# Transformer encoder block: two attention branches, gates, output projection and feed-forward network

A Trainium2 kernel in Tile, and a series of changes to it. Each change is traced through the code, then its result is given.

The normalised input is turned by TensorE into `hT_hi` and `hT_lo`, a float32r value and its remainder, and each projection sums three matmul terms over them. Branch B runs in units through PSUM banks of `psum1`. Branch A then loops over `AH * NT` tiles and calls `fill` to interleave the gate products of `gate_steps`. Those products follow a seven-product block scheme: `order_g` lists the steps, `turn_into` overwrites quarters of `hT_hi` and `hT_lo` with token differences kept in `t_d`, and partial sums wait in `u_d`. Tile orders accesses and grants slots, while `issue_after` and `queue_behind` add issue-order edges.

## The inputs

The reference program's inputs, by name, type and shape:

~~~text
x: float32 [1, 1024, 1024]
meta_tokens: float32 [16, 1024]
norm_mix: float32 [1, 1024]
w_in: float32 [1, 1024, 4352]
lambda_q1: float32 [1, 64]
lambda_k1: float32 [1, 64]
lambda_q2: float32 [1, 64]
lambda_k2: float32 [1, 64]
subln_gain: float32 [1, 128]
sink_logits: float32 [1, 8]
w_branch_a: float32 [1, 512, 1024]
w_branch_b: float32 [1, 512, 1024]
w_out: float32 [1, 1024, 1024]
norm_ffn: float32 [1, 1024]
w_ff_gate: float32 [1, 1024, 2816]
w_ff_up: float32 [1, 1024, 2816]
w_ff_down: float32 [1, 2816, 1024]
norm_final: float32 [1024]
~~~

## The kernel

This version passes the check below. Parts that the changes do not touch are left out, as marked.

~~~python
from contextlib import ExitStack
from itertools import chain
import concourse.bass as bass
import concourse.tile as tile
from concourse import mybir
from concourse.masks import make_identity
from concourse._compat import with_exitstack
F32 = mybir.dt.float32
F32R = mybir.dt.float32r
BF16 = mybir.dt.bfloat16
I32 = mybir.dt.int32
AF = mybir.ActivationFunctionType
ALU = mybir.AluOpType
AX = mybir.AxisListType
PSUM = bass.MemoryType.PSUM
DRAM = bass.MemoryType.DRAM
P = 128
S = 1024
D = 1024
NM = 16
L = S + NM
DC = D // P
L_ROW = 1088
NT = S // P
HD = 64
AH = 4
BH = 8
BG = 2
FF = 2816
NF = FF // P
EPS = 1e-6
LAMBDA_INIT = 0.2
FAR = 1e32
SC = 3
N_WAIT = 3
PP2 = 2
COMBINE_POOL = (0, 1, 2, 3)
SLOTS = "ssgsggntssgsggntgnt", "ssggsggntssgsggntgnt", "ssgsgntssgsgntgnt"
SLOTS_LAST = "ggggntgntnt"
S_BUFS = (2, 2)
AT_BUFS = 2
G_BUFS = 3
ROOM = 16
HOLD = 22
GT_BUFS = 4
WB_BUFS = 3
G_HEAD = 6
G_FIRST = 8
QK_BUFS = 3
W_BUFS = 2
X_BUFS = 2
T_LAG = 1
V_AT = 2
E_STEPS = 1
QA_FIRST = 6
OP_BUFS = 8
RING_RAW = 5
PAD = 96
P_BUFS = 10
S_TMP = 2
C_BUFS = 16
STAGGER = 3
LAST_V = 6
NJ = NF // 2
SCHED = dict(schedule_with_timeline_sim=True)
C_QA, C_KA, C_VA, C_QB, C_KB, C_VB, C_GA, C_GB = 0, 512, 1024, 1536, 2048, 2176, 2304, 3328
@with_exitstack
def encoder_block(ctx: ExitStack, tc: tile.TileContext, x, meta, norm_mix, w_in, lq1, lk1, lq2, lk2,
# ... lines 69 to 74 left out
    def f32(ap):
        return ap.bitcast(F32)
    def pool(name, side="left", space=None, bufs=1):
        kw = {} if space is None else {"space": space}
        if space is not DRAM:
            kw["reuse_waits"] = "tile"
        cm = tc.tile_pool(name=name, bufs=bufs, side=side, **kw)
        p = cm.__enter__()
        return p, lambda: cm.__exit__(None, None, None)
# ... lines 84 to 86 left out
    def bank(p, tag, name, bufs):
        return p.tile([P, 512], F32, tag=tag, name=name, bufs=bufs)
    qa_d = [dram.tile([2, P, S], F32, name=f"qa_d{h}") for h in range(AH)]
    ka_d = [dram.tile([2, 192, L], F32, name=f"ka_d{h}") for h in range(AH)]
    qb_d = dram.tile([P, 4, 512], F32, name="qb_d")
    va_d = [dram.tile([P, 2, 9, P], F32, name=f"va_d{h}") for h in range(AH)]
    g_d = [dram.tile([P, S], F32, name=f"g_d{i}") for i in range(16)]
    t_d = [dram.tile([P, 2, 4, 512], F32, name=f"t_d{i}") for i in range(4)]
    u_d = [dram.tile([P, 512], F32, name=f"u_d{i}") for i in range(9)]
    ya_d = [dram.tile([P, S], F32, name=f"ya_d{h}") for h in range(4)]
    yb_d = [dram.tile([2 * P, S], F32, name=f"yb_d{h}") for h in range(2)]
    ident = const.tile([P, P], F32, name="ident")
    make_identity(nc, ident)
    ones = const.tile([P, 1], F32, name="ones")
    nc.gpsimd.memset(ones, 1.0)
    neg_half = const.tile([P, 4], F32, name="neg_half")
    const.tile([P, ROOM], F32, name="room")
    nc.gpsimd.memset(neg_half, -0.5)
    def split(hi, lo, src, lo_eng):
        high = nc.scalar.activation(hi, src, AF.Copy)
        lo_eng.tensor_tensor(lo, src, f32(hi), ALU.subtract)
        return high
    def rstd_of(ss, n, parts, name):
        r = small.tile([P, 1], F32, tag="rstd", name=name)
        nc.gpsimd.tensor_scalar(r[:parts], ss, 1.0 / n, EPS, ALU.mult, ALU.add)
        nc.gpsimd.tensor_tensor(r[:parts], r[:parts], neg_half[:parts, 0:1], ALU.pow)
        return r
    def row(p, src, n, name):
        t = p.tile([P, n], F32, name=name, bufs=1)
        nc.sync.dma_start(t, src.broadcast_to([P, n]))
        return t
    squares, normals = [], []
    def normed(p, src, parts, gain, name, tag="xn", bufs=2, on_pool=False):
        xn = p.tile([P, D], F32, tag=tag, name=f"xn_{name}", bufs=bufs)
        ss = small.tile([P, 1], F32, tag="ss", name=f"ss_{name}")
# ... lines 122 to 133 left out
        return xn
    def transposed(pp, xn, parts, hi, lo, at, name):
        highs = []
        for b in range(2):
            pt = pp(f"ptn_{name}_{b}").rearrange("p (c t) -> p c t", c=4)
            for c in range(4):
                k = 4 * b + c
                turned = nc.tensor.transpose(pt[:, c, :parts], xn[:parts, k * P:(k + 1) * P], ident[:parts, :parts])
            h = hi[:, 4 * b:4 * b + 4, at:at + parts]
            highs.append(nc.scalar.activation(h, pt[:, :, :parts], AF.Copy))
            low = nc.vector.tensor_tensor(lo[:, 4 * b:4 * b + 4, at:at + parts], pt[:, :, :parts], f32(h), ALU.subtract)
        return highs, low, turned
    acon, close_acon = pool("acon", "right")
    hpool, close_hpool = pool("hpool", "right")
    wpool, close_wpool = pool("wpool", "right")
    stage, close_stage = pool("stage", "right")
    psumg, close_psumg = pool("psumg", space=PSUM)
    psum1, close_psum1 = pool("psum1", space=PSUM)
    turn_pp = [0]
    def pp_bank(name):
        i = turn_pp[0] % 3
        turn_pp[0] += 1
        return bank(psum1, "pp", name, 1) if i == 2 else bank(psumg, f"pp{i}", name, 1)
    hT_hi = hpool.tile([P, DC, L_ROW], F32R, name="hT_hi")
    hT_lo = hpool.tile([P, DC, L_ROW], F32R, name="hT_lo")
    Q_CHUNKS = [(0, 512), (512, 512)]
    A_CHUNKS = [(0, 352), (352, 352), (704, 336)]
    KB_CHUNKS = [(0, 256), (256, 256), (512, 256), (768, 272)]
    QB_CHUNKS = [(0, 256), (256, 256), (512, 256), (768, 256)]
    K_CHUNKS = [(0, 384), (384, 384), (768, 272)]
    queue = []
    raw_w = {}
    def preload(col):
        w = raw_w[col] = wpool.tile([P, DC, P], F32, tag="w", name=f"w_c{col}", bufs=2)
        nc.sync.dma_start(w, w_in[:, col:col + P].rearrange("(c p) n -> p c n", p=P))
    def prep(col, name, p=None, lo_eng=None):
# ... lines 170 to 173 left out
        wh = p.tile([P, DC, P], F32R, tag="wh", name=f"wh_{name}", bufs=bufs)
        wl = p.tile([P, DC, P], F32R, tag="wl", name=f"wl_{name}", bufs=bufs)
# ... lines 176 to 182 left out
    def ensure(n):
        while order and len(prepped) < n:
            col = order.pop(0)
            prepped[col] = prep(col, f"c{col}", lo_eng=nc.vector if col == C_QB else None)
    turning_v = []
    def project_steps(col, chunks, name, evac, hi_first=False):
        wh, wl = prepped.pop(col)
        terms = [(wh, hT_hi), (wh, hT_lo), (wl, hT_hi)]
# ... lines 191 to 202 left out
    def project_slowly(col, chunks, name, evac):
        ensure(1)
        for i, last in enumerate(project_steps(col, chunks, name, evac)):
            if i % DC == V_AT and turning_v:
                next(turning_v[0], None)
            yield last
        ensure(W_BUFS - 1)
    def project(col, chunks, name, evac):
        for _ in project_slowly(col, chunks, name, evac):
            pass
    def evac_split(scale, consume):
        def run(ps, at, n):
            st = stage.tile([P, 2, 512], F32R, tag="qk", name="qk_stage", bufs=QK_BUFS)
# ... lines 216 to 224 left out
    def project_v(col, name, evac, copies=2, turn_bank=None):
        vt = bpool.tile([P, S + P], F32, tag="vt", name=f"vt_{name}", bufs=1)
# ... lines 227 to 241 left out
    def flush_v():
        for g in turning_v:
            for _ in g:
                pass
    kvpool, close_kvpool = pool("kvpool")
    for m in (1, 0):
        kvpool.tile([P, S], F32R, tag=f"q{m}", name=f"q{m}_room")
        kvpool.tile([P, 2, L], F32R, tag=f"k{m}", name=f"k{m}_room")
    bpool, close_bpool = pool("bpool")
    kb = [kvpool.tile([P, 2, NT, 144], F32R, tag="v", name="kb0"), bpool.tile([P, 2, NT, 144], F32R, name="kb1")]
    vb = [bpool.tile([P, 9, P], F32R, name=f"vb{g}") for g in range(BG)]
    mds = [bpool.tile([P, P], F32, name=f"bmd{i}") for i in range(2)]
    tms = [bpool.tile([P, 4, P], F32R, name=f"btm{i}") for i in range(2)]
    for i in range(2):
        nc.gpsimd.memset(f32(tms[i]), 0.0)
    columns = bpool.tile([P, 64], F32, name="columns")
# ... lines 258 to 274 left out
    def vb_evac(pt, k0, nb, kp):
        for g in range(BG):
            src = pt[:, :, 64 * g:64 * g + 64]
            hi = vb[g][:kp, k0:k0 + nb, 0:64]
            lo = vb[g][:kp, k0:k0 + nb, 64:128]
            nc.scalar.activation(hi, src, AF.Copy)
            nc.vector.tensor_tensor(lo, src, f32(hi), ALU.subtract)
    HALF = (slice(0, 512), slice(512, S))
    def tokens_mixed():
        for c in range(4):
            x = kvpool.tile([P, 4, 512], F32, tag="k0", name=f"tmix_{c}")
            x11, x12, x21, x22 = (x[:, i] for i in range(4))
            def whole(i):
                at = slice(2 * i, 2 * i + 2)
                src = [f32(h)[:, 4 * i + c, 0:S].rearrange("p (a n) -> p a n", a=2) for h in (hT_hi, hT_lo)]
                nc.gpsimd.tensor_tensor(x[:, at], src[0], src[1], ALU.add)
            def kept(k, t):
                st = kvpool.tile([P, 2, 512], F32R, tag=("q1", "q0")[k % 2], name=f"tst{k}_{c}")
                split(st[:, 0], st[:, 1], t, nc.gpsimd)
                nc.sync.dma_start(t_d[k][:, :, c, :], f32(st))
            whole(0)
            nc.gpsimd.tensor_tensor(x11, x12, x11, ALU.subtract)
            kept(0, x11)
            yield
            whole(1)
            nc.gpsimd.tensor_tensor(x12, x22, x12, ALU.subtract)
            kept(1, x12)
            yield
            nc.gpsimd.tensor_tensor(x22, x22, x11, ALU.subtract)
            kept(2, x22)
            yield
            nc.gpsimd.tensor_tensor(x21, x21, x22, ALU.subtract)
            kept(3, x21)
            yield
    mixing = tokens_mixed()
    scaled = []
    last_unit, quarters = [], []
    def queue_behind(late, first):
        for product in late:
            tc.add_manual_dep(product.ins, first.ins.name,
                              mybir.DependencyInfo(mybir.DependencyClass.NoSync, mybir.DependencyReason.DATA),
                              reason="queue_behind")
    def new_qb(g, half):
        p, tag = (bpool, "qb1") if half else (kvpool, "k1")
        return p.tile([P, 4, 512], F32R, tag=tag, name=f"qb{g}_{half}", bufs=1)
    def qb_steps(g, qb, jj):
        j = 2 * g + jj
        def consume(st, at, n):
            for par in range(2):
                for hl in range(2):
                    to = f32(qb[at // 512]) if at // 512 in qb else qb_d
                    nc.sync.dma_start(to[64 * hl:64 * hl + 64, 2 * jj + par, at % 512:at % 512 + n],
                                      st[64 * par:64 * par + 64, hl, :n])
        return project_steps(C_QB + j * P, QB_CHUNKS if j < 2 else Q_CHUNKS, f"qb{j}", evac_split(qbs[:, j:j + 1], consume),
                             hi_first=j < 2)
    def project_qb(g, qb):
        for jj in range(2):
            ensure(1)
            for _ in qb_steps(g, qb, jj):
                pass
            ensure(W_BUFS - 1)
    def attend_b(g, t, qb):
# ... lines 337 to 339 left out
        W = nb * 144
        j0 = b0 - t + 1
        tb = tbx[:, j0:j0 + nb, :].rearrange("p j k -> p (j k)")
        st = bpool.tile([P, 4, 432], F32, tag="bs", name=f"bs_{nm}", bufs=2)
        mn = small.tile([P, 4], F32, tag="bmn", name=f"bmn_{nm}")
        dn = small.tile([P, 4], F32, tag="bdn", name=f"bdn_{nm}")
        es = small.tile([P, 4], F32, tag="bes", name=f"bes_{nm}")
# ... lines 347 to 355 left out
        for r in range(4):
            nc.scalar.activation(st[:, r, :W], st[:, r, :W], AF.Exp, bias=mn[:, r:r + 1], scale=-1.0,
                                 accum_out=dn[:, r:r + 1])
        nc.scalar.activation(es, es, AF.Exp)
        nc.vector.tensor_tensor(dn, dn, es, ALU.add)
        nc.vector.reciprocal(dn, dn)
        for r in range(4):
            scaled.append(nc.gpsimd.tensor_scalar(st[:, r, :W], st[:, r, :W], dn[:, r:r + 1], 1.0, ALU.mult, ALU.mult))
        md = mds[t % 2]
        own = (t - b0) * 144 + P
        nc.gpsimd.tensor_copy(md.rearrange("p (r a k) -> p r a k", r=4, a=2),
                              st[:, :, own:own + NM].unsqueeze(2).broadcast_to([P, 4, 2, NM]))
        def finish():
            py = bank(psum1, "by", f"bpy_{nm}", 1)
            for k in [8, *range(b0, b1)]:
                o = (k - b0) * 144
                pt = bank(psum1, "bt", f"bpt_{nm}_{k}", 2).rearrange("p (r t) -> p r t", r=4)
                steps = last_unit if (g, t) == (BG - 1, NT - 1) else []
                steps.append([])
                if k == 8:
                    steps[-1].append(nc.tensor.transpose(pt[:, 0, :], md, ident))
                    steps.append([])
                    tm = tms[t % 2]
                    hi = bpool.tile([P, P], F32R, tag="bmh", name=f"bmh_{nm}", bufs=1)
                    nc.scalar.activation(hi, pt[:, 0, :], AF.Copy, scale=of_hi)
                    for r in range(4):
                        at = slice(32 * r, 32 * r + 32)
                        nc.vector.scalar_tensor_tensor(tm[at, r], pt[at, 0, :], of_x[at], f32(hi[at]), ALU.mult, ALU.subtract)
                    steps[-1].append(nc.tensor.matmul(py, vb[g][:, 8, :], tm.rearrange("p r t -> p (r t)"), start=True, stop=False))
                    continue
                for r in range(4):
                    steps[-1].append(nc.tensor.transpose(pt[:, r, :], st[:, r, o:o + P], ident))
                steps.append([])
                tr = bpool.tile([P, 2, 4, P], F32R, tag="btr", name=f"btr_{nm}_{k}", bufs=4)
                nc.scalar.activation(tr[:, 0], pt, AF.Copy)
                nc.vector.tensor_tensor(tr[:, 1], pt, f32(tr[:, 0]), ALU.subtract)
                for hl in range(2):
                    steps[-1].append(nc.tensor.matmul(py, vb[g][:, k, :], tr[:, hl].rearrange("p r t -> p (r t)"),
                                                      start=False, stop=(k == b1 - 1 and hl == 1)))
            y1 = bpool.tile([64, 512], F32, tag="by1", name=f"by1_{nm}", bufs=2)
            nc.scalar.copy(y1, py[64:128])
            nc.vector.tensor_tensor(y1, py[0:64], y1, ALU.add)
            nc.sync.dma_start(yb_d[g][:, t * P:(t + 1) * P].rearrange("(r d) t -> d r t", r=4),
                              y1.rearrange("d (r t) -> d r t", r=4))
        return finish
    qb = {half: new_qb(0, half) for half in range(2)}
    qbs = acon.tile([P, 4], F32, name="qbs")
# ... lines 403 to 405 left out
    gmix = bpool.tile([P, D], F32, tag="bys", name="gmix", bufs=1)
    xts, xns, done, early = {}, {}, [], []
    def load_x(t, behind=None):
        xts[t] = bpool.tile([P, D], F32, tag="btr", name=f"x_{t}", bufs=4)
        to, src = (xts[t], x[t * P:(t + 1) * P, :]) if t < NT else (xts[t][:NM], meta)
        if behind is None:
            nc.sync.dma_start(to, src)
# ... lines 413 to 415 left out
    def norm_x(t, gain=None):
        parts = P if t < NT else NM
        i = len(done)
        done.append(t)
        tag, bufs = ("vt", 1) if i % 3 == 2 else ("bs", 2)
        xns[t] = normed(bpool, xts.pop(t)[:parts], parts, gain or gmix, f"a{t}", tag=tag, bufs=bufs)
    def turn_x(t):
        parts = P if t < NT else NM
        return transposed(lambda name: bank(psum1, ("bt", "bs")[t % 2], name, 2), xns.pop(t), parts, hT_hi, hT_lo, t * P, f"a{t}")
# ... lines 425 to 434 left out
    zeros = bpool.tile([P, 512], BF16, tag="by1", name="zeros", bufs=2)
# ... lines 436 to 438 left out
    rows = bpool.tile([DC, P], F32, tag="by1", name="gain_rows", bufs=2)
# ... lines 440 to 458 left out
    w_q1 = bpool.tile([P, D], F32, tag="btr", name="w_q1", bufs=4).rearrange("p (c n) -> p c n", n=P)
# ... lines 460 to 474 left out
    q1_h, q1_l = (kvpool.tile([P, DC, P], F32R, tag=tag, name=f"w{tag}") for tag in ("q1", "q0"))
# ... lines 476 to 485 left out
    p_q1 = qb_steps(0, qb, 1)
    def behind(steps, others):
        for i in range(DC):
            with tc.issue_after(others[i // 5].ins):
                product = next(steps)
            yield product
# ... lines 492 to 528 left out
    dist = acon.tile([P, 1920], F32, name="dist")
    tbx = bpool.tile([P, 448], F32, name="tbx")[:, 0:432].rearrange("p (j k) -> p j k", j=3)
    acon.tile([P, 48], F32, name="acon_pad")
    hold = tc.issue_after(low.ins)
    hold.__enter__()
    for i in range(2):
        cols = slice(960 * i, 960 * i + 960)
        it = bpool.tile([P, 960], I32, tag="btr", name=f"it{i}", bufs=4)
        nc.gpsimd.iota(it, [[-1, 960]], base=896 - 960 * i, channel_multiplier=1)
        nc.vector.tensor_copy(dist[:, cols], it)
        neg = bpool.tile([P, 960], F32, tag="btr", name=f"neg{i}", bufs=4)
        nc.vector.tensor_scalar(neg, dist[:, cols], -1.0, None, ALU.mult)
        nc.vector.tensor_tensor(dist[:, cols], dist[:, cols], neg, ALU.max)
    far = bpool.tile([P, 384], F32, tag="btr", name="far", bufs=4)
# ... lines 543 to 549 left out
    far_a = acon.tile([P, 1], F32, name="far_a")
    nc.gpsimd.memset(far_a, 3e38)
    gsub = acon.tile([P, 1], F32, name="gsub")
# ... lines 553 to 556 left out
    sinkb = acon.tile([P, BH], F32, name="sinkb")
    with tc.issue_after(highs[-1].ins):
        nc.scalar.dma_start(sinkb, sink.broadcast_to([P, BH]))
    nsink = acon.tile([P, BH], F32, name="nsink")
    with tc.issue_after(bound.ins):
        nc.vector.tensor_scalar(nsink, sinkb, -1.0, None, ALU.mult)
    neglam = acon.tile([P, 1], F32, name="neglam")
    lam_in = bpool.tile([P, 4, HD], F32, tag="by1", name="lam_in", bufs=2)
# ... lines 565 to 567 left out
    lam_p = bpool.tile([P, 2, HD], F32, tag="bys", name="lam_p", bufs=1)
    nc.vector.tensor_tensor(lam_p, lam_in[:, 0::2, :], lam_in[:, 1::2, :], ALU.mult)
    lam_s = acon.tile([P, 2], F32, name="lam_s")
# ... lines 571 to 576 left out
    def project_qa(h):
        def q_consume(st, at, n):
            for m in range(2):
                nc.sync.dma_start(qa_d[h][m, :, at:at + n].rearrange("(a d) t -> d a t", a=2),
                                  st[64 * m:64 * m + 64, :, :n])
        return project_slowly(C_QA + h * P, Q_CHUNKS, f"qa{h}", evac_split(-(2.0 ** (2 * h - 1)), q_consume))
    def project_kva(h):
        def k_consume(st, at, n):
            for m in range(2):
                nc.sync.dma_start(ka_d[h][m, 0:P, at:at + n].rearrange("(a d) t -> d a t", a=2),
                                  st[64 * m:64 * m + 64, :, :n])
                nc.sync.dma_start(ka_d[h][m, P:192, at:at + n], st[64 * m:64 * m + 64, 0, :n])
        def va_evac(pt, k0, nb, kp):
            vs = stage.tile([P, 2, 4, P], F32R, tag="qk", name="va_stage", bufs=QK_BUFS)
            hi, lo = vs[:kp, 0, :nb, :], vs[:kp, 1, :nb, :]
            nc.scalar.activation(hi, pt, AF.Copy)
            nc.vector.tensor_tensor(lo, pt, f32(hi), ALU.subtract)
            nc.sync.dma_start(va_d[h][:kp, :, k0:k0 + nb, :], f32(vs)[:kp, :, :nb, :])
        project_v(C_VA + h * P, f"va{h}", va_evac)
        project(C_KA + h * P, K_CHUNKS, f"ka{h}", evac_split(None, k_consume))
    def units_b(g, qb, tiles, pending):
        for t in tiles:
# ... lines 599 to 605 left out
            if len(pending) > 1:
                with tc.high_priority():
                    pending.pop(0)()
    def all_of(steps):
        for _ in steps:
            pass
# ... lines 612 to 637 left out
    def branch_w(p, o, src, nme, raw=None, low=None, tag="wh"):
        w = (raw_tile(f"wbr{nme}_{o}")[:, 0:512] if raw is None else raw).rearrange("p (c n) -> p c n", n=P)
        if raw is None:
            nc.sync.dma_start(w, src[:, o * P:(o + 1) * P].rearrange("(c p) n -> p c n", p=P))
        wh = p.tile([P, 2, 4, P], F32R, tag=tag, name=f"wbh{nme}_{o}", bufs=WB_BUFS)
        split(wh[:, 0], wh[:, 1], w, low or nc.gpsimd)
        return wh
    def branch_mm(ps, w, src, tk):
        for j in range(4):
            for n, (a, b) in enumerate(((0, 0), (0, 1), (1, 0))):
                nc.tensor.matmul(ps, w[:, a, j, :], src(j, b, tk),
                                 start=(j == 0 and n == 0), stop=(j == 3 and n == 2))
    close_stage()
    gstage, close_stage = pool("gstage", "right")
    gwork, close_gwork = pool("gwork", "right")
    apool, close_apool = pool("apool")
    psum2, close_psum2 = pool("psum2", space=PSUM)
    for tag, bufs in (("acc", 1), ("sc", SC)):
        bank(psum2, tag, f"{tag}_room", bufs)
    G_COLS = [C_GB + 2 * k * P for k in range(4)] + [C_GA + 2 * k * P for k in range(4)] + [C_QA + 2 * P]
    Q_PAIR = 8
    N_SPLIT = 2
    first_g = [(0, 1), (1, 1), (0, 2), (1, 2)]
    for k in (2, 3, 4, 5, 6, Q_PAIR):
        first_g += [(k, 1), (k, 6), (k, 2)] + ([(0, 6)] if k == 6 else [])
    first_g += [(7, 1), (7, 2), (7, 6), (1, 6)]
    second_g = [Q_PAIR, *range(8)]
    behind_g = dict(zip(second_g, second_g[1:]))
    order_g = first_g + [(k, p) for k in second_g for p in (5, 3, 7, 4)]
    n_first = len(first_g)
    uses_g = []
    for n, (k, p) in enumerate(order_g):
        if n >= n_first:
            uses_g.append([("s", k, 1), ("s", k, 0)] if p == 5 else [])
        else:
            uses_g.append({1: [("f", k, 0)], 2: [], 6: [("f", k, 1)] if k >= N_SPLIT else [("m", k, 0), ("m", k, 1)]}[p])
    loads_g = [u for us in uses_g for u in us]
    raw_g, ops_g, n_loaded, n_freed, n_made = {}, {}, [0], [0], [0]
    def load_g():
        while n_loaded[0] < min(len(loads_g), n_freed[0] + 4):
            kind, k, i = key = loads_g[n_loaded[0]]
            p, tag = ((wpool, "w"), (gwork, "w2"))[n_loaded[0] // 2 % 2]
            n_loaded[0] += 1
            col = G_COLS[k] + i * P
            w = raw_g[key] = p.tile([P, DC, P], F32, tag=tag, name=f"wg_{kind}{k}_{i}", bufs=2)
            with ExitStack() as after:
                if n_loaded[0] > 4:
                    after.enter_context(tc.issue_after(keys_a[0].ins))
                raws_g.append(nc.sync.dma_start(w, w_in[:, col:col + P].rearrange("(c p) n -> p c n", p=P)))
    sums_g, keys_a, raws_g, values_in, turned_t, made_g = {}, [], [], [], {}, []
    def weights_g(n):
        k, p = order_g[n]
        load_g()
        tt = nc.gpsimd.tensor_tensor
        nm = f"{k}_{p}"
        kind = "s" if n >= n_first else "m" if p == 6 and k < N_SPLIT else "f"
        wa, wb = raw_g[kind, k, 0], raw_g.get((kind, k, 1))
        a11, a12 = wa[:, 0:4], wa[:, 4:8]
        if wb is not None:
            a21, a22 = wb[:, 0:4], wb[:, 4:8]
        if p == 1:
            src = a11
        elif p == 2:
            src = a12
            n_freed[0] += 1 if k < N_SPLIT else 2 if k != 7 else 0
        elif p == 6:
            tt(a21, a21, a22, ALU.add)
            tt(a21, a21, a11, ALU.subtract)
            src = a21
            if k < N_SPLIT or k == 7:
                n_freed[0] += 2
        elif p == 5:
            src = sums_g[k] = gwork.tile([P, 4, P], F32, tag="s", name=f"s1g_{k}", bufs=1)
            tt(src, a21, a22, ALU.add)
        elif p == 7:
            tt(a21, a11, a21, ALU.subtract)
            src = a21
        elif p == 3:
            tt(a12, a12, a11, ALU.add)
            tt(a12, a12, sums_g.pop(k), ALU.subtract)
            src = a12
        else:
            src = a22
            n_freed[0] += 2
        op = ops_g[n] = wpool.tile([P, 2, 4, P], F32R, tag=("wh", "wl")[n % 2], name=f"wopg_{nm}", bufs=W_BUFS)
        with ExitStack() as after:
            if made_g:
                after.enter_context(tc.issue_after(made_g[-1].ins))
            nc.gpsimd.tensor_copy(op[:, 0], src)
            made_g.append(tt(op[:, 1], src, f32(op[:, 0]), ALU.subtract))
    def ensure_g(n):
        while n_made[0] < min(n, len(order_g)):
            weights_g(n_made[0])
            n_made[0] += 1
    RIGHT_G = {1: (0, 0), 6: (0, 1), 2: (1, 0), 5: (0, 0), 7: (0, 1), 3: (1, 1), 4: (1, 0)}
    LAST_T = {(0, 1): (2,), (7, 1): (0,), (7, 2): (3,), (1, 6): (1,)}
    INTO_T = {2: (0, 1), 0: (0, 0), 1: (0, 1), 3: (1, 0)}
    def turn_into(i):
        d, t = INTO_T[i]
        for c in (range(4) if i == 1 else (slice(0, 4),)):
            for hl, h in enumerate((hT_hi, hT_lo)):
                with ExitStack() as after:
                    if i == 2:
                        after.enter_context(tc.issue_after(raws_g[3].ins))
                    elif i == 0:
                        after.enter_context(tc.issue_after(values_in[1].ins))
                    elif i == 3:
                        after.enter_context(tc.issue_after(turned_t[0].ins))
                    to = f32(h)[:, 4 * d:4 * d + 4, HALF[t]]
                    last = nc.sync.dma_start(to[:, c], t_d[i][:, hl, c])
        turned_t[i] = last
    def gate_steps():
        banks, kept = {}, {}
        def stage_g(name):
            return gstage.tile([P, 512], F32, tag="g", name=name, bufs=G_BUFS)
        def kept_g(name):
            return gstage.tile([P, 512], F32, tag="u", name=name, bufs=4)
        held_stores = []
        def store(src, o, t):
            held_stores.append((g_d[o][:, HALF[t]], src))
        def keep_q(total, block, t):
            h = 2 + block
            scale = -(2.0 ** (2 * h - 1))
            hi, lo = (gstage.tile([P, 512], F32R, tag="g", name=f"{n}_{h}_{t}", bufs=G_BUFS) for n in ("qhi", "qlo"))
            nc.scalar.activation(hi, total, AF.Copy, scale=scale)
            nc.vector.scalar_tensor_tensor(lo, total, scale, f32(hi), ALU.mult, ALU.subtract)
            for m in range(2):
                for a, part in enumerate((hi, lo)):
                    held_stores.append((qa_d[h][m, 64 * a:64 * a + 64, HALF[t]], f32(part)[64 * m:64 * m + 64]))
            n_kept[0] += 1
        def flush_stores():
            if values_in:
                with tc.issue_after(values_in[0].ins):
                    while held_stores:
                        nc.sync.dma_start(*held_stores.pop(0))
        held_pp, last_pp = [None, None], [-1, -2]
        def take(n, k, p):
            i = min((i for i in range(2) if held_pp[i] is None), key=last_pp.__getitem__)
            held_pp[i], last_pp[i] = (k, p), n
            return bank(psumg, f"pp{i}", f"pg_{k}_{p}", 1)
        add = nc.vector.tensor_tensor
        for n, (k, p) in enumerate(order_g):
            ensure_g(n + 1)
            k_next = {(6, 6): 0, (7, 1): 1, (7, 2): Q_PAIR}.get((k, p), behind_g.get(k) if p == 3 else None)
            if k_next is not None:
                kept[k_next] = kept_g(f"u_{k_next}")
                nc.sync.dma_start(kept[k_next], u_d[k_next])
            if n == n_first - 1 or (p == 4 and k in behind_g):
                nxt = second_g[0] if n < n_first else behind_g[k]
                banks["next"] = take(n, nxt, 5)
                nc.scalar.copy(banks["next"], kept[nxt])
            op = ops_g.pop(n)
            if p == 5:
# ... lines 791 to 793 left out
            if p in (1, 2):
                banks[1, k] = banks.get((1, k), banks[1])
            ps = banks[1, k] if p in (1, 2) else banks[{3: 5, 4: 7}.get(p, p)]
            for i in range(2):
                if held_pp[i] == (k, {2: 1, 3: 5, 4: 7}.get(p, p)):
                    last_pp[i] = n
                    if p not in (1, 5, 7):
                        held_pp[i] = None
            d, t = RIGHT_G[p]
            for c in range(4):
                for i, (x, h) in enumerate(((0, hT_hi), (0, hT_lo), (1, hT_hi))):
                    product = nc.tensor.matmul(ps, op[:, x, c, :], h[:, 4 * d + c, HALF[t]],
                                     start=(p in (1, 6, 7) and c == 0 and i == 0),
                                     stop=(p in (2, 6, 3, 4) and c == 3 and i == 2), skip_group_check=True)
                if c == 3:
                    if p == 1:
                        p1 = kept_g(f"p1_{k}")
                        nc.scalar.copy(p1, ps)
                        if k < N_SPLIT:
                            held_stores.append((u_d[k], p1))
                        else:
                            kept[k] = p1
                    elif k == Q_PAIR and p != 6 and p != 5:
                        if p in (7, 4):
                            total = kept.pop("q") if p == 7 else kept[k]
# ... lines 819 to 837 left out
                    else:
                        st = stage_g(f"g{p}_{k}")
                        if p == 3:
                            nc.scalar.copy(st, ps)
                        else:
                            add(st, ps, kept[k], ALU.add)
                        store(st, 2 * k + (p == 4), int(p == 3))
                    for i in LAST_T.get((k, p), ()):
                        turn_into(i)
                    flush_stores()
                    if p == 4:
                        del kept[k]
                quarters.append(product)
                yield
            ensure_g(n + 4)
    apool.tile([P, 9, 2, 256], F32R, tag="at", name="at_room", bufs=AT_BUFS)
    far_m = [(gstage if i > 1 else apool).tile([P, 336], F32, name=f"far_m{i}") for i in range(3)]
    def far_copy(n):
        if n < AH * NT:
            nc.gpsimd.tensor_copy(far_m[n % 3][:, 0:S - 704], dist[:, 1600 - n % NT * P:1600 - n % NT * P + S - 704])
    for i in range(3):
        nc.gpsimd.memset(far_m[i][:, S - 704:], 0.0)
        if i < 2:
            far_copy(i)
    s0s = [apool.tile([P, 9 * P], F32, name=f"as0_{i}") for i in range(2)]
    for i in range(2):
        nc.gpsimd.memset(s0s[i][:, L + 2 * NM:], 0.0)
    def load_a(h):
        p = kvpool
        qs, ks = [None, None], [None, None]
        for m in (1, 0):
            q = qs[m] = p.tile([P, S], F32R, tag=f"q{m}", name=f"aq{h}_{m}")
            k = ks[m] = p.tile([P, 2, L], F32R, tag=f"k{m}", name=f"ak{h}_{m}")
# ... lines 871 to 877 left out
        v = p.tile([P, 2, 9, P], F32R, tag="v", name=f"av{h}")
        nc.gpsimd.memset(f32(v)[:, 0, 8, :], 0.0)
        return qs, ks, v
    def load_v(h, va):
        with tc.issue_after(keys_a[h].ins):
            nc.sync.dma_start(f32(va)[:, :, 0:8, :], va_d[h][:, :, 0:8, :])
            nc.sync.dma_start(f32(va)[:2 * NM, 0, 8, :], va_d[h][:2 * NM, 0, 8, :])
            values_in.append(nc.sync.dma_start(f32(va)[2 * NM:3 * NM, 0, 8, :], va_d[h][:NM, 1, 8, :]))
    sum_a = {}
    def scores_a(h, t, ld, s):
# ... lines 888 to 890 left out
        mn = small.tile([P, 2, 4], F32, tag="amn", name=f"amn_{nm}")
        dn = small.tile([P, 2], F32, tag="adn", name=f"adn_{nm}")
        if t % 4 == 0:
            sum_a[h, t // 4] = small.tile([P, 4], F32, tag="asum", name=f"asum_{nm}")
# ... lines 895 to 898 left out
        for m in (1, 0):
            s[m] = s0s[t % 2] if m == 0 else apool.tile([P, L], F32, tag="s1", name=f"as1_{nm}", bufs=S_BUFS[1])
            two = psum2.tile([P, 2, 512], F32, tag="two", name=f"aps2_{nm}_{m}", bufs=1)
# ... lines 902 to 924 left out
    def transpose_a(h, t, s, at_):
        i = t % 2
        for b in range(3):
# ... lines 928 to 937 left out
            yield
    def values_a(h, t, v, at_, py):
        cols = slice(t % 4 // 2 * 256, t % 4 // 2 * 256 + 256)
        for part in range(3):
# ... lines 942 to 947 left out
    def normed_a(h, c, py):
        nm = f"{h}_{c}"
        ysq = gwork.tile([P, 512], F32, tag="ysq", name=f"ysq_{nm}", bufs=1)
        nc.scalar.activation(ysq, py, AF.Square)
        yg = gstage.tile([P, 512], F32, tag="yg", name=f"yg_{nm}", bufs=2)
# ... lines 953 to 957 left out
        f = small.tile([P, 4], F32, tag="af", name=f"af_{nm}", bufs=2)
        sums = sum_a.pop((h, c))
        e = small.tile([P, 4], F32, tag="ae", name=f"ae_{nm}", bufs=2)
# ... lines 961 to 974 left out
    def fill(n):
        while n > 0 and n_gates[0] > 0:
            n, n_gates[0] = n - 1, n_gates[0] - 1
            next(gates, None)
    acc, valued = [None], []
    def turn(done):
        h, t, s, at_, v = done
        yield from transpose_a(h, t, s[0], at_)
# ... lines 983 to 996 left out
    def step_tail():
        while tail and next(tail[0], True):
            tail.pop(0)
    for n in range(AH * NT + T_LAG):
# ... lines 1001 to 1003 left out
        if n < AH * NT:
            h, t = divmod(n, NT)
            if t == 0:
                assert h < 2 or n_kept[0] == 4
                with ExitStack() as first:
                    if not h:
                        first.enter_context(tc.high_priority())
                    ld = load_a(h)
                    load_v(h, ld[2])
                if not h:
                    ensure_g(4)
                fill(G_HEAD if h else G_FIRST)
                if not h:
                    for i, steps in enumerate(last_unit):
                        queue_behind(steps, quarters[(1, 3, 3, 5, 5, 7)[i]])
                if not h:
                    order_pool.__exit__(None, None, None)
            if t % 2 == 0:
                at_ = apool.tile([P, 9, 2, 256], F32R, tag="at", name=f"at{h}_{t}", bufs=AT_BUFS)
# ... lines 1023 to 1025 left out
        if n >= T_LAG:
            turning = turn(tiles[n - T_LAG])
        for what in SLOTS[n % 2 if n < 2 * NT else 2] if n < AH * NT else SLOTS_LAST:
            if what == "s":
                next(scoring, None)
# ... lines 1031 to 1049 left out
    def half_op(p, name):
        return p.tile([P, 2, 4, 512], F32R, name=name)
    def block_pair(i, name, dtype):
        return bops.tile([P, 2, 4, 512], dtype, tag=f"x{i}", name=name, bufs=1)
# ... lines 1054 to 1062 left out
    def gate_tile(name):
        return ypool.tile([P, 512], F32, tag="gt", name=name, bufs=GT_BUFS)
    first_gt = [gate_tile(f"gt_0_{o}") for o in range(2)]
    yb_t = []
    def split_yb(p, j0):
        for j in (j0, j0 + 1):
            yb_t.append(p.tile([P, 2, S], F32R, name=f"yb{j}"))
        for h in range(2):
            cols = slice(h * 512, h * 512 + 512)
            for k in (j0, j0 + 1):
                split(yb_t[k][:, 0, cols], yb_t[k][:, 1, cols], (a12, w11)[h][:, k], nc.vector)
    ybpool, close_yb = pool("ybpool")
    split_yb(ybpool, 0)
    while tail:
        step_tail()
        fill(1)
    while n_made[0] < len(order_g):
        fill(1)
    close_gwork()
# ... lines 1082 to 1086 left out
    close_psumg()
# ... lines 1088 to 1090 left out
    close_acon()
    psum3, close_psum3 = pool("psum3", space=PSUM)
    def ps_bank(name):
        return bank(psum3, "bank", name, 4)
    n_gated = [0]
    def ps_bank_t(name):
        return bank(psum3, "bank_t", name, 4)
    pad, close_pad = pool("pad", "right")
    pad.tile([P, PAD // 4], F32, name="pad")
    ring, close_ring = pool("ring", "right")
    def op_tile(name):
        return ring.tile([P, 2, 512], F32R, tag="op", name=name, bufs=OP_BUFS)
    def raw_tile(name):
        return ring.tile([P, 1024], F32, tag="raw", name=name, bufs=RING_RAW)
    keep, close_keep = pool("keep", "right")
    a21, a22 = (keep.tile([P, 4, 512], F32, name=f"m_{n}") for n in ("21", "22"))
    def merged(o, half):
        return ((a11, a21), (a12, a22))[o // 4][half][:, o % 4]
    wopool, close_wo = pool("wopool", "right")
    w12, w21 = (wopool.tile([P, 4, 512], F32, name=f"w{n}") for n in ("12", "21"))
    def yb(j, b, tk):
        return yb_t[j][:, b, tk]
    ya_t, raw_ya = {}, {}
    def load_ya(half):
        for i in range(2):
            raw_ya[half, i] = raw_tile(f"raw_ya{half}_{i}")
            for k in range(2):
                nc.sync.dma_start(raw_ya[half, i][:, k * 512:k * 512 + 512], ya_d[2 * i + k][:, half * 512:half * 512 + 512])
    def split_ya(half, j):
        hi, lo = (ya0[:, b, j] for b in range(2)) if half == 0 else (ya_t[j][:, b] for b in range(2))
        split(hi, lo, raw_ya[half, j // 2][:, j % 2 * 512:j % 2 * 512 + 512], nc.vector)
    def ya(j, b, tk):
        return ya_t[j][:, b] if tk.start else ya0[:, b, j]
# ... lines 1124 to 1126 left out
    def right_o(p, j):
        src = {1: w11, 2: w21, 6: obpools.get("t2"), 5: w11, 3: obpools.get("w22"), 7: w12, 4: w21}[p][:, j]
        i = (1, 2, 6, 5, 3, 7, 4).index(p) % 2
        ob = rights[p, j] = obpools[i].tile([P, 2, 512], F32R, tag="ob_o", name=f"ob_o{p}_{j}", bufs=4)
        split(ob[:, 0], ob[:, 1], src, nc.vector)
    def left_o(p, j):
        oa = lefts[p, j] = op_tile(f"oa_o{p}_{j}")
        split(oa[:, 0], oa[:, 1], {1: a11, 2: a12, 6: asum, 5: a11, 3: a12}[p][:, j], nc.vector)
    def left_t(p, u):
        oa = lefts[p, u] = op_tile(f"oa_o{p}_{u}").rearrange("p a (c n) -> p a c n", n=P)
        split(oa[:, 0], oa[:, 1], {7: a21, 4: a22}[p][:, :, u * P:(u + 1) * P], nc.vector)
    obpools[0] = wopool
    def load_wo(w, row, col):
        nc.sync.dma_start(w, w_o[row * 512:row * 512 + 512, col * 512:col * 512 + 512].rearrange("(c p) n -> p c n", p=P))
# ... lines 1141 to 1171 left out
    for j in range(4):
        ya_t[j] = yapool.tile([P, 2, 512], F32R, name=f"ya1_{j}")
# ... lines 1174 to 1177 left out
    t2 = obpools["t2"] = t2pool.tile([P, 4, 512], F32, name="t2")
# ... lines 1179 to 1212 left out
    with tc.issue_after(gate_ops[-1].ins):
        nc.scalar.activation(small.tile([P, 1], F32, tag="rstd", name="silu_of_one"), ones, AF.Silu)
# ... lines 1215 to 1218 left out
    def h2_tile(name):
        return h2pool.tile([P, D], F32, tag="h2", name=name, bufs=NT)
# ... lines 1221 to 1225 left out
    first_f = [late_pool.tile([P, 1024], F32, name=f"first_f{i}") for i in range(2)]
    h2_d = [dram.tile([P, D], F32, name=f"h2_d{t}") for t in range(NT)]
    def out_add(t, q, ps):
        cols = slice(q * 512, q * 512 + 512)
        nc.vector.tensor_tensor(h2[t][:, cols], h2[t][:, cols], ps, ALU.add)
    first, rest, order_pm = (1, 2), (6, 5, 7, 3, 4), (1, 2, 6, 5, 7, 3, 4)
    N_EARLY, N_KEPT = 4, 1
# ... lines 1233 to 1238 left out
    a_d = {p: [dram.tile([P, 512], F32, name=f"aop_{p}_{j}") for j in range(NJ)] for p in order_pm}
# ... lines 1240 to 1264 left out
    def weights(i, fp, p):
# ... lines 1266 to 1272 left out
        if p == 6:
            s1 = temps[i, fp] = spools[0].tile([P, 4, P], F32, tag="s", name=f"s1_{nm}", bufs=S_TMP)
# ... lines 1275 to 1287 left out
        def block(row, col, out):
            r = (2 * j + row) * P
            nc.sync.dma_start(out, w_d[r:r + P, col * 512:col * 512 + 512])
# ... lines 1291 to 1301 left out
    def ops_pm(p, j):
# ... lines 1303 to 1305 left out
        left, tmp = ra[:, 0:512], ra[:, 512:]
        def later(*steps):
            late.extend(steps)
        if p == 1:
# ... lines 1310 to 1330 left out
    def four(t):
        return t.rearrange("p (c t) -> p c t", c=4)
    xns, sums_t, held = {}, {}, {}
    def norm_f(t):
        xn = raw_tile(f"xn_f{t}")
        ss = small.tile([P, 1], F32, tag="ss", name=f"ss_f{t}")
# ... lines 1337 to 1379 left out
    def product_o(p, j, u):
        oa, ob = lefts[p, j], rights[p, j]
        for k, (a, b) in enumerate(((0, 0), (0, 1), (1, 0))):
            nc.tensor.matmul(sets_o[p][u], oa[:, a, u * P:(u + 1) * P], ob[:, b, :],
                             start=(p in (1, 5) and j == 0 and k == 0),
                             stop=(p in (2, 3) and j == 3 and k == 2), skip_group_check=True)
    def product_t(p, u):
        oa = lefts[p, u]
        for j in range(4):
            for a, b in ((0, 0), (0, 1), (1, 0)):
                nc.tensor.matmul(set1[u], oa[:, a, j, :], rights[p, j][:, b, :], start=False,
                                 stop=(p == 4 and j == 3 and a == 1), skip_group_check=True)
# ... lines 1392 to 1419 left out
    TURN_O = {2: 0, 3: 1, 4: 2, 5: 3, 6: 4}
# ... lines 1421 to 1441 left out
    def p_tile(name):
        return pcopy.tile([P, 512], F32, tag="pc", name=name, bufs=P_BUFS)
    def c_tile(name):
        return cpools[0].tile([P, 512], F32, tag="c", name=name, bufs=C_BUFS) if cpools else p_tile(name)
    def split_t(u, ps_):
        cols = slice(u * P, u * P + P)
        for p in ps_:
            split(t_ops[p][:, 0, :, cols], t_ops[p][:, 1, :, cols], sums_t[u][p], nc.vector)
    st, copied = {}, []
    def product_f(fp, p, i):
# ... lines 1452 to 1465 left out
        g = st.setdefault(("c", fp), {})
        def result(key, src, other=None):
            if i == 0:
                c = g[key] = (p_tile if key == "11" and fp < N_EARLY else c_tile)(f"c_{nm}_{key}")
# ... lines 1470 to 1508 left out
    TURN = {0: 5, 2: 6, 4: 7}
    SPLIT = {
# ... lines 1511 to 1534 left out
    y = ypool.tile([P, NT, D], F32, name="y")
    wtpool, close_wt = pool("wtpool")
    wt.update({n: wtpool.tile([P, NJ, 512], F32, name=f"wd_{n}") for n in "abcde"})
    upool, close_u = pool("upool")
    nfin = upool.tile([P, D], F32, name="nfin")
# ... lines 1540 to 1544 left out
    BANKS = {1: 1, 6: 1, 7: 1, 4: 1, 2: 2, 5: 5, 3: 5}
    TARGET = {1: (0, 0), 2: (0, 0), 6: (0, 1), 3: (0, 1), 5: (1, 1), 7: (1, 1), 4: (1, 0)}
    LOADS = {2: (0, 0, 0), 6: (4, 0, 1), 5: (4, 1, 1), 3: (4, 1, 0)}
# ... lines 1548 to 1557 left out
    def evict(p, u):
# ... lines 1559 to 1563 left out
        if p in (2, 3, 7, 4):
            if t not in sums:
                sums[t] = upool.tile([P, 2], F32, name=f"ss_o{t}")
            sq = upool.tile([P, 512], F32, tag="sq", name=f"sq_{t}_{col}", bufs=2)
# ... lines 1568 to 1579 left out
        o = upool.tile([P, D], F32, tag="o", name=f"o_{t}", bufs=2)
        r = small.tile([P, 1], F32, tag="rstd", name=f"rstd_o{t}")
# ... lines 1582 to 1590 left out
    def finish_last(t, src):
        ss = sums[t]
        r = small.tile([P, 1], F32, tag="rstd", name=f"rstd_o{t}")
# ... lines 1594 to 1596 left out
        o = upool.tile([P, D], F32, tag="o", name=f"o_{t}", bufs=2)
# ... lines 1598 to 1601 left out
    def advance_all():
        for g in list(running):
            if next(g, True):
                running.remove(g)
# ... lines 1606 to 1649 left out
_INS = ['x', 'meta_tokens', 'norm_mix', 'w_in', 'lambda_q1', 'lambda_k1', 'lambda_q2', 'lambda_k2',
        'subln_gain', 'sink_logits', 'w_branch_a', 'w_branch_b', 'w_out', 'norm_ffn', 'w_ff_gate',
        'w_ff_up', 'w_ff_down', 'norm_final']
_OUTS = [((1, 1024, 1024), 'float32')]
def kernel(**inputs):
# ... lines 1655 to 1661 left out
    for name in _INS:
        a = _np.ascontiguousarray(inputs[name])
        arrays[f"in_{name}_dram"] = a
        args.append(nc.dram_tensor(f"in_{name}_dram", a.shape, _mybir.dt.from_np(a.dtype), kind="ExternalInput").ap())
    for i, (shape, dtype) in enumerate(_OUTS):
        dt = _mybir.dt.from_np(_np.dtype(dtype))
        args.append(nc.dram_tensor(f"out_{i}_dram", shape, dt, kind="ExternalOutput").ap())
# ... lines 1669 to 1674 left out
~~~

## The check

Each version is built for the chip and then run in the instruction-level simulator with its race detector on. The run must end, and the outputs must be finite and agree with the reference within bounds. A version can fail by a data race (a PSUM bank conflict among them), a semaphore race, a deadlock, NaN or inf, wrong values, a read of memory that it has not written, or a refusal by the build. The simulator fills memory that was never written with NaN and refuses most reads of bytes that still belong to an earlier tile. Tile gives a tile its slot at its first write; tiles of one tag take their slots in the order in which the code first writes them, while other ready work may be reordered; a deadlock over slots is found when the kernel is built.

## Change 1, to the kernel above

~~~diff
--- before.py
+++ after.py
@@ -366,7 +366,7 @@
         nc.gpsimd.tensor_copy(md.rearrange("p (r a k) -> p r a k", r=4, a=2),
                               st[:, :, own:own + NM].unsqueeze(2).broadcast_to([P, 4, 2, NM]))
         def finish():
-            py = bank(psum1, "by", f"bpy_{nm}", 1)
+            py = bank(psum1, *("by", f"bpy_{nm}", 1) if (g, t) != (BG - 1, NT - 1) else ("bs", f"bpy_{nm}", 2))
             for k in [8, *range(b0, b1)]:
                 o = (k - b0) * 144
                 pt = bank(psum1, "bt", f"bpt_{nm}_{k}", 2).rearrange("p (r t) -> p r t", r=4)
@@ -395,8 +395,9 @@
             y1 = bpool.tile([64, 512], F32, tag="by1", name=f"by1_{nm}", bufs=2)
             nc.scalar.copy(y1, py[64:128])
             nc.vector.tensor_tensor(y1, py[0:64], y1, ALU.add)
-            nc.sync.dma_start(yb_d[g][:, t * P:(t + 1) * P].rearrange("(r d) t -> d r t", r=4),
-                              y1.rearrange("d (r t) -> d r t", r=4))
+            queue = nc.scalar if (g, t) == (BG - 1, NT - 1) else nc.sync
+            queue.dma_start(yb_d[g][:, t * P:(t + 1) * P].rearrange("(r d) t -> d r t", r=4),
+                            y1.rearrange("d (r t) -> d r t", r=4))
         return finish
     qb = {half: new_qb(0, half) for half in range(2)}
     qbs = acon.tile([P, 4], F32, name="qbs")
@@ -672,6 +673,7 @@
         else:
             uses_g.append({1: [("f", k, 0)], 2: [], 6: [("f", k, 1)] if k >= N_SPLIT else [("m", k, 0), ("m", k, 1)]}[p])
     loads_g = [u for us in uses_g for u in us]
+    load_of = {}
     raw_g, ops_g, n_loaded, n_freed, n_made = {}, {}, [0], [0], [0]
     def load_g():
         while n_loaded[0] < min(len(loads_g), n_freed[0] + 4):
@@ -684,6 +686,7 @@
                 if n_loaded[0] > 4:
                     after.enter_context(tc.issue_after(keys_a[0].ins))
                 raws_g.append(nc.sync.dma_start(w, w_in[:, col:col + P].rearrange("(c p) n -> p c n", p=P)))
+                load_of[key] = raws_g[-1]
     sums_g, keys_a, raws_g, values_in, turned_t, made_g = {}, [], [], [], {}, []
     def weights_g(n):
         k, p = order_g[n]
@@ -699,12 +702,12 @@
             src = a11
         elif p == 2:
             src = a12
-            n_freed[0] += 1 if k < N_SPLIT else 2 if k != 7 else 0
+            n_freed[0] += 1 if k < N_SPLIT else 2
         elif p == 6:
             tt(a21, a21, a22, ALU.add)
             tt(a21, a21, a11, ALU.subtract)
             src = a21
-            if k < N_SPLIT or k == 7:
+            if k < N_SPLIT:
                 n_freed[0] += 2
         elif p == 5:
             src = sums_g[k] = gwork.tile([P, 4, P], F32, tag="s", name=f"s1g_{k}", bufs=1)
@@ -741,6 +744,8 @@
                         after.enter_context(tc.issue_after(raws_g[3].ins))
                     elif i == 0:
                         after.enter_context(tc.issue_after(values_in[1].ins))
+                    elif i == 1:
+                        after.enter_context(tc.issue_after(load_of["s", Q_PAIR, 0].ins))
                     elif i == 3:
                         after.enter_context(tc.issue_after(turned_t[0].ins))
                     to = f32(h)[:, 4 * d:4 * d + 4, HALF[t]]
@@ -778,7 +783,7 @@
         add = nc.vector.tensor_tensor
         for n, (k, p) in enumerate(order_g):
             ensure_g(n + 1)
-            k_next = {(6, 6): 0, (7, 1): 1, (7, 2): Q_PAIR}.get((k, p), behind_g.get(k) if p == 3 else None)
+            k_next = {(6, 6): 0, (Q_PAIR, 6): 1, (7, 1): Q_PAIR}.get((k, p), behind_g.get(k) if p == 7 else None)
             if k_next is not None:
                 kept[k_next] = kept_g(f"u_{k_next}")
                 nc.sync.dma_start(kept[k_next], u_d[k_next])
~~~

The change moves the last unit's `py` to `bs` and its store to `nc.scalar`, frees the raw weights of `k` 7 at `p` 2, loads `u_d` blocks at other steps, and orders `turn_into(1)` after a weight load. Two things are to be checked: whether `(7, 6)` reads its raw tiles before later loads reuse their slots, and whether the four `u` slots suffice for the moved `kept_g` loads.

In `first_g` step `(7, 2)` precedes `(7, 6)`, and its weights now raise `n_freed[0]` from 16 to 18. `load_g()` at the head of the `(7, 6)` weights therefore traces loads 20 and 21, `("s", Q_PAIR, 1)` and `("s", Q_PAIR, 0)`, into tag `"w"`, whose two slots hold loads 16 and 17, the raw tiles of `k` 7. A slot is granted at the first write and released only after every accessor of its holder, so both loads wait for `tt(a21, a21, a22, ALU.add)` and the subtract behind it, and the one in the slot of load 17 for the operand writes too. Those wait for neither load. The key that `turn_into(1)` looks up at `(1, 6)` is set by then.

`kept_g` has `bufs=4`. From `(6, 6)` on its printed calls run `u_0` at `(6, 6)`, `p1_8` at `(8, 1)`, `u_1` at `(8, 6)`, then `u_8` and `p1_7` at `(7, 1)`. The first-pass steps of `k` 2 to 6 and of `k` 0 end by `(0, 6)`, before `(8, 1)`, so the last four tiles fit the four slots. In the second pass the next block arrives at `p` 7, beside `kept[k]`, and is copied at `p` 4.

Verdict: it passes the check.

Result: the version passed the check.

## Change 2, on top of change 1

~~~diff
--- before.py
+++ after.py
@@ -733,7 +733,7 @@
             weights_g(n_made[0])
             n_made[0] += 1
     RIGHT_G = {1: (0, 0), 6: (0, 1), 2: (1, 0), 5: (0, 0), 7: (0, 1), 3: (1, 1), 4: (1, 0)}
-    LAST_T = {(0, 1): (2,), (7, 1): (0,), (7, 2): (3,), (1, 6): (1,)}
+    LAST_T = {(0, 1): (2,), (7, 1): (0,), (7, 6): (1,), (7, 2): (3,)}
     INTO_T = {2: (0, 1), 0: (0, 0), 1: (0, 1), 3: (1, 0)}
     def turn_into(i):
         d, t = INTO_T[i]
~~~

The change makes `turn_into(1)` run after step `(7, 6)` of `order_g` instead of after step `(1, 6)`. Two things are to be checked: whether no first-pass step after `(7, 6)` reads the quarter of `hT_hi` and `hT_lo` that `turn_into(1)` overwrites, and whether `load_of["s", Q_PAIR, 0]` is set by the time `turn_into(1)` looks it up.

`INTO_T[1]` is `(0, 1)`: chunks 0 to 3, tokens 512 to 1023 of `hT_hi` and `hT_lo`. `RIGHT_G[6]` names the same quarter, so every `p` 6 step reads it and wants `t_d[2]`, which `turn_into(2)` put there after step `(0, 1)`. The version it starts from ends the first pass with `first_g += [(7, 1), (7, 2), (7, 6), (1, 6)]`, so one more `p` 6 step follows `(7, 6)`.

At `c == 3` of `(7, 6)` the new entry calls `turn_into(1)`, whose DMAs write `t_d[1]` over the quarter. The twelve matmuls of `(1, 6)` are traced afterwards, and the tracked read-after-write makes them wait for those DMAs. No race arises; they read `x22 - x12` in place of `t_d[2]`.

The lookup itself holds: `(7, 2)` raises `n_freed[0]` to 18, so load 21, `("s", Q_PAIR, 0)`, is traced in the weights of `(7, 6)`, before that step's matmuls. The product `(1, 6)` is therefore finite but formed from the wrong operand, and the gate columns of block 1 carry the error into the output.

Verdict: it gives wrong values.

Result: the version gave wrong values.

~~~text
output 0 (1, 1024, 1024): relative error 1.594e-01 (under 2e-2 is asked for); farthest at (0, 911, 951): -15.91911792755127 for -8.155421257019043
~~~

## Change 3, on top of change 1

This one passes the check and is taken as given; a later change starts from it.

~~~diff
--- before.py
+++ after.py
@@ -660,11 +660,11 @@
     N_SPLIT = 2
     first_g = [(0, 1), (1, 1), (0, 2), (1, 2)]
     for k in (2, 3, 4, 5, 6, Q_PAIR):
-        first_g += [(k, 1), (k, 6), (k, 2)] + ([(0, 6)] if k == 6 else [])
-    first_g += [(7, 1), (7, 2), (7, 6), (1, 6)]
+        first_g += [(k, 1), (k, 6), (k, 2)] + ([(k != 6, 6)] if k > 5 else [])
+    first_g += [(7, 1), (7, 6), (7, 2)]
     second_g = [Q_PAIR, *range(8)]
     behind_g = dict(zip(second_g, second_g[1:]))
-    order_g = first_g + [(k, p) for k in second_g for p in (5, 3, 7, 4)]
+    order_g = first_g + [(k, p) for k in second_g for p in (5, 7, 3, 4)]
     n_first = len(first_g)
     uses_g = []
     for n, (k, p) in enumerate(order_g):
@@ -733,7 +733,7 @@
             weights_g(n_made[0])
             n_made[0] += 1
     RIGHT_G = {1: (0, 0), 6: (0, 1), 2: (1, 0), 5: (0, 0), 7: (0, 1), 3: (1, 1), 4: (1, 0)}
-    LAST_T = {(0, 1): (2,), (7, 1): (0,), (7, 2): (3,), (1, 6): (1,)}
+    LAST_T = {(0, 1): (2,), (7, 1): (0,), (7, 6): (1,), (7, 2): (3,)}
     INTO_T = {2: (0, 1), 0: (0, 0), 1: (0, 1), 3: (1, 0)}
     def turn_into(i):
         d, t = INTO_T[i]
~~~

## Change 4, to the kernel above

~~~diff
--- before.py
+++ after.py
@@ -147,13 +147,10 @@
     hpool, close_hpool = pool("hpool", "right")
     wpool, close_wpool = pool("wpool", "right")
     stage, close_stage = pool("stage", "right")
-    psumg, close_psumg = pool("psumg", space=PSUM)
+    psum2 = None
     psum1, close_psum1 = pool("psum1", space=PSUM)
-    turn_pp = [0]
     def pp_bank(name):
-        i = turn_pp[0] % 3
-        turn_pp[0] += 1
-        return bank(psum1, "pp", name, 1) if i == 2 else bank(psumg, f"pp{i}", name, 1)
+        return bank(psum1, "pp", name, 3 if psum1 is not psum2 else PP2)
     hT_hi = hpool.tile([P, DC, L_ROW], F32R, name="hT_hi")
     hT_lo = hpool.tile([P, DC, L_ROW], F32R, name="hT_lo")
     Q_CHUNKS = [(0, 512), (512, 512)]
@@ -370,28 +367,24 @@
             for k in [8, *range(b0, b1)]:
                 o = (k - b0) * 144
                 pt = bank(psum1, "bt", f"bpt_{nm}_{k}", 2).rearrange("p (r t) -> p r t", r=4)
-                steps = last_unit if (g, t) == (BG - 1, NT - 1) else []
-                steps.append([])
                 if k == 8:
-                    steps[-1].append(nc.tensor.transpose(pt[:, 0, :], md, ident))
-                    steps.append([])
+                    nc.tensor.transpose(pt[:, 0, :], md, ident)
                     tm = tms[t % 2]
                     hi = bpool.tile([P, P], F32R, tag="bmh", name=f"bmh_{nm}", bufs=1)
                     nc.scalar.activation(hi, pt[:, 0, :], AF.Copy, scale=of_hi)
                     for r in range(4):
                         at = slice(32 * r, 32 * r + 32)
                         nc.vector.scalar_tensor_tensor(tm[at, r], pt[at, 0, :], of_x[at], f32(hi[at]), ALU.mult, ALU.subtract)
-                    steps[-1].append(nc.tensor.matmul(py, vb[g][:, 8, :], tm.rearrange("p r t -> p (r t)"), start=True, stop=False))
+                    nc.tensor.matmul(py, vb[g][:, 8, :], tm.rearrange("p r t -> p (r t)"), start=True, stop=False)
                     continue
                 for r in range(4):
-                    steps[-1].append(nc.tensor.transpose(pt[:, r, :], st[:, r, o:o + P], ident))
-                steps.append([])
+                    nc.tensor.transpose(pt[:, r, :], st[:, r, o:o + P], ident)
                 tr = bpool.tile([P, 2, 4, P], F32R, tag="btr", name=f"btr_{nm}_{k}", bufs=4)
                 nc.scalar.activation(tr[:, 0], pt, AF.Copy)
                 nc.vector.tensor_tensor(tr[:, 1], pt, f32(tr[:, 0]), ALU.subtract)
                 for hl in range(2):
-                    steps[-1].append(nc.tensor.matmul(py, vb[g][:, k, :], tr[:, hl].rearrange("p r t -> p (r t)"),
-                                                      start=False, stop=(k == b1 - 1 and hl == 1)))
+                    nc.tensor.matmul(py, vb[g][:, k, :], tr[:, hl].rearrange("p r t -> p (r t)"),
+                                     start=False, stop=(k == b1 - 1 and hl == 1))
             y1 = bpool.tile([64, 512], F32, tag="by1", name=f"by1_{nm}", bufs=2)
             nc.scalar.copy(y1, py[64:128])
             nc.vector.tensor_tensor(y1, py[0:64], y1, ALU.add)
@@ -652,7 +645,7 @@
     gwork, close_gwork = pool("gwork", "right")
     apool, close_apool = pool("apool")
     psum2, close_psum2 = pool("psum2", space=PSUM)
-    for tag, bufs in (("acc", 1), ("sc", SC)):
+    for tag, bufs in (("acc", 1), ("sc", SC), ("pp0", 1), ("pp1", 1)):
         bank(psum2, tag, f"{tag}_room", bufs)
     G_COLS = [C_GB + 2 * k * P for k in range(4)] + [C_GA + 2 * k * P for k in range(4)] + [C_QA + 2 * P]
     Q_PAIR = 8
@@ -774,7 +767,7 @@
         def take(n, k, p):
             i = min((i for i in range(2) if held_pp[i] is None), key=last_pp.__getitem__)
             held_pp[i], last_pp[i] = (k, p), n
-            return bank(psumg, f"pp{i}", f"pg_{k}_{p}", 1)
+            return bank(psum2, f"pp{i}", f"pg_{k}_{p}", 1)
         add = nc.vector.tensor_tensor
         for n, (k, p) in enumerate(order_g):
             ensure_g(n + 1)
@@ -802,7 +795,7 @@
             d, t = RIGHT_G[p]
             for c in range(4):
                 for i, (x, h) in enumerate(((0, hT_hi), (0, hT_lo), (1, hT_hi))):
-                    product = nc.tensor.matmul(ps, op[:, x, c, :], h[:, 4 * d + c, HALF[t]],
+                    nc.tensor.matmul(ps, op[:, x, c, :], h[:, 4 * d + c, HALF[t]],
                                      start=(p in (1, 6, 7) and c == 0 and i == 0),
                                      stop=(p in (2, 6, 3, 4) and c == 3 and i == 2), skip_group_check=True)
                 if c == 3:
@@ -847,7 +840,6 @@
                     flush_stores()
                     if p == 4:
                         del kept[k]
-                quarters.append(product)
                 yield
             ensure_g(n + 4)
     apool.tile([P, 9, 2, 256], F32R, tag="at", name="at_room", bufs=AT_BUFS)
@@ -1014,9 +1006,6 @@
                     ensure_g(4)
                 fill(G_HEAD if h else G_FIRST)
                 if not h:
-                    for i, steps in enumerate(last_unit):
-                        queue_behind(steps, quarters[(1, 3, 3, 5, 5, 7)[i]])
-                if not h:
                     order_pool.__exit__(None, None, None)
             if t % 2 == 0:
                 at_ = apool.tile([P, 9, 2, 256], F32R, tag="at", name=f"at{h}_{t}", bufs=AT_BUFS)
@@ -1084,7 +1073,6 @@
     order_pe.__exit__(None, None, None)
     fill(1000)
     close_psum2()
-    close_psumg()
     close_stage()
     close_wpool()
     close_hpool()
~~~

The change removes `psumg`, placing the three projection banks in `psum1` and the gate banks `pp0` and `pp1` in `psum2`, and drops the ordering of the last unit behind `quarters`. Two things are to be checked: whether the tags of `psum1` and `psum2` each fit the eight PSUM banks, and whether the gate matmuls can wait for banks that `psum1` still holds without a deadlock.

`psum1 is not psum2` is true while `psum2` is `None` and after it becomes a pool, so `pp_bank` asks for 3 `"pp"` banks. With `"by"` 1, `"bt"` 2 and `"bs"` 2, `psum1` holds 8. In `psum2`, `"acc"` takes 1, `"sc"` takes 3, `"pp0"` and `"pp1"` 1 each, and `"two"`, at `[P, 2, 512]` in F32, is 4 KiB or 2 banks, again 8. The kernel's pools of 2, 6 and 6 banks could not stand side by side in eight, so `psum2` already lay over `psum1`. Each fits.

A gate bank's first write now waits for the release of the `psum1` tile beneath it, and that release waits for the tile's accessors: the matmuls and transposes that write it, and the reads by ScalarE and VectorE. The loop `queue_behind(steps, quarters[(1, 3, 3, 5, 5, 7)[i]])`, which made the last unit's PE work wait for gate products, is deleted. The remaining waits point one way: the accessors of the `psum1` tiles beneath finish, and `take` gets `pp0` and `pp1`. No circle closes.

Verdict: it passes the check.

Result: the version passed the check.

## Change 5, on top of change 3

~~~diff
--- before.py
+++ after.py
@@ -308,7 +308,7 @@
             yield
     mixing = tokens_mixed()
     scaled = []
-    last_unit, quarters = [], []
+    last_unit, quarters, sums_b = [], [], []
     def queue_behind(late, first):
         for product in late:
             tc.add_manual_dep(product.ins, first.ins.name,
@@ -366,7 +366,7 @@
         nc.gpsimd.tensor_copy(md.rearrange("p (r a k) -> p r a k", r=4, a=2),
                               st[:, :, own:own + NM].unsqueeze(2).broadcast_to([P, 4, 2, NM]))
         def finish():
-            py = bank(psum1, *("by", f"bpy_{nm}", 1) if (g, t) != (BG - 1, NT - 1) else ("bs", f"bpy_{nm}", 2))
+            py = bank(psum1, "by", f"bpy_{nm}", 1)
             for k in [8, *range(b0, b1)]:
                 o = (k - b0) * 144
                 pt = bank(psum1, "bt", f"bpt_{nm}_{k}", 2).rearrange("p (r t) -> p r t", r=4)
@@ -377,10 +377,13 @@
                     steps.append([])
                     tm = tms[t % 2]
                     hi = bpool.tile([P, P], F32R, tag="bmh", name=f"bmh_{nm}", bufs=1)
-                    nc.scalar.activation(hi, pt[:, 0, :], AF.Copy, scale=of_hi)
+                    high = nc.scalar.activation(hi, pt[:, 0, :], AF.Copy, scale=of_hi)
                     for r in range(4):
                         at = slice(32 * r, 32 * r + 32)
-                        nc.vector.scalar_tensor_tensor(tm[at, r], pt[at, 0, :], of_x[at], f32(hi[at]), ALU.mult, ALU.subtract)
+                        low = nc.vector.scalar_tensor_tensor(tm[at, r], pt[at, 0, :], of_x[at], f32(hi[at]), ALU.mult, ALU.subtract)
+                    if (g, t) == (BG - 1, NT - 1):
+                        for late, first in zip(sums_b[-1], (high, low)):
+                            queue_behind([late], first)
                     steps[-1].append(nc.tensor.matmul(py, vb[g][:, 8, :], tm.rearrange("p r t -> p (r t)"), start=True, stop=False))
                     continue
                 for r in range(4):
@@ -393,8 +396,7 @@
                     steps[-1].append(nc.tensor.matmul(py, vb[g][:, k, :], tr[:, hl].rearrange("p r t -> p (r t)"),
                                                       start=False, stop=(k == b1 - 1 and hl == 1)))
             y1 = bpool.tile([64, 512], F32, tag="by1", name=f"by1_{nm}", bufs=2)
-            nc.scalar.copy(y1, py[64:128])
-            nc.vector.tensor_tensor(y1, py[0:64], y1, ALU.add)
+            sums_b.append((nc.scalar.copy(y1, py[64:128]), nc.vector.tensor_tensor(y1, py[0:64], y1, ALU.add)))
             queue = nc.scalar if (g, t) == (BG - 1, NT - 1) else nc.sync
             queue.dma_start(yb_d[g][:, t * P:(t + 1) * P].rearrange("(r d) t -> d r t", r=4),
                             y1.rearrange("d (r t) -> d r t", r=4))
@@ -723,14 +725,14 @@
             src = a22
             n_freed[0] += 2
         op = ops_g[n] = wpool.tile([P, 2, 4, P], F32R, tag=("wh", "wl")[n % 2], name=f"wopg_{nm}", bufs=W_BUFS)
-        with ExitStack() as after:
-            if made_g:
-                after.enter_context(tc.issue_after(made_g[-1].ins))
-            nc.gpsimd.tensor_copy(op[:, 0], src)
-            made_g.append(tt(op[:, 1], src, f32(op[:, 0]), ALU.subtract))
+        nc.gpsimd.tensor_copy(op[:, 0], src)
+        made_g.append(tt(op[:, 1], src, f32(op[:, 0]), ALU.subtract))
     def ensure_g(n):
         while n_made[0] < min(n, len(order_g)):
-            weights_g(n_made[0])
+            with ExitStack() as after:
+                if made_g:
+                    after.enter_context(tc.issue_after(made_g[-1].ins))
+                weights_g(n_made[0])
             n_made[0] += 1
     RIGHT_G = {1: (0, 0), 6: (0, 1), 2: (1, 0), 5: (0, 0), 7: (0, 1), 3: (1, 1), 4: (1, 0)}
     LAST_T = {(0, 1): (2,), (7, 1): (0,), (7, 6): (1,), (7, 2): (3,)}
~~~

The change returns the last unit's `py` to `by`, queues the preceding unit's `y1` copy and add behind the last unit's `high` and `low`, and widens `issue_after` to all of `weights_g`. Two things are to be checked: whether `high` and `low` can run while the preceding `py` still holds the one `by` bank, and whether the wider `issue_after` adds no edge that closes a cycle with the weight loads.

`high` reads `pt`, a `"bt"` bank, and writes `hi`; `low` writes `tm`. Neither touches `py`, and `py` gets its slot at its first write, the matmul on `tm`, which follows both. The preceding unit's `pt` banks and its `hi` are freed by reads that come before its own last matmuls, so before its copy and add. The last unit's transpose waits for `quarters[1]`, a product in `psumg` that needs no `"by"` bank. The order is `high` then copy, `low` then add, release of `"by"`, and the last unit's first matmul: a chain, not a ring.

`issue_after(made_g[-1].ins)` ties only instructions on that instruction's engine, GpSimd. The loads in `load_g` go out on `nc.sync` and gain no edge; the in-place sums do, behind the previous operand's subtract. Load `j` reuses the slot of one of the two loads of the pair before it in its tag and is traced only once `n_freed[0]` exceeds `j - 4`, after that tile's last reader. Load waits and new edges therefore both point to instructions traced earlier, which among themselves cannot close a cycle; the edges of `queue_behind` into the gate products end at `quarters[7]`, and operands 0 and 1 behind those products have no in-place sums.

Verdict: it passes the check.

Result: the version passed the check.
